# A change to a kernel

A Trainium2 kernel in Tile for eight cores. Each change is traced through the code before it is run; then its result is given, and at the end why.

## The inputs

From the reference program:

~~~python
D_MODEL = 1024
BATCH = 1
SEQ = 1024
DEPTH = 1
N_HEADS = 8
HEAD_DIM = 64
N_KV_HEADS = 2
GROUP = N_HEADS // N_KV_HEADS
ATTN_WIDTH = N_HEADS * HEAD_DIM
KV_WIDTH = 2 * N_KV_HEADS * HEAD_DIM
N_NSA_BRANCHES = 3
CMP_BLOCK = 32
CMP_STRIDE = 16
CMP_HIDDEN = 64
SEL_BLOCK = 64
SEL_TOP_N = 16
WINDOW = 512
Q_BLOCK = 128
POOL_GROUPS = 4
POOL_GROUP_DIM = 128
POOL_WIDTH = POOL_GROUPS * POOL_GROUP_DIM
POOL_WINDOWS = (2, 4, 8, 16)
N_MIXERS = 2
D_FF = 4 * D_MODEL
IN_WIDTH = ATTN_WIDTH + N_NSA_BRANCHES * KV_WIDTH + N_NSA_BRANCHES * N_HEADS + POOL_WIDTH + N_MIXERS * D_MODEL
EPS = 1e-6
NEG = -1e30
FORCE = 1e6
kernel_name = "nsa_pool_gated_hybrid"
_drawn_inputs = setup_float32
def setup_float32(seed: int = 0) -> dict:
    key = jax.random.key(0)
    ks = jax.random.split(key, 16)
    def nrm(k, shape, fan_in):
        return jax.random.normal(k, shape, jnp.float32) * (fan_in ** -0.5)
    def gain(k, shape):
        return 1.0 + 0.02 * jax.random.normal(k, shape, jnp.float32)
    return {
        "x": jax.random.normal(ks[0], (BATCH, SEQ, D_MODEL), jnp.float32),
        "norm1_g": gain(ks[1], (DEPTH, D_MODEL)),
        "w_in": nrm(ks[2], (DEPTH, D_MODEL, IN_WIDTH), D_MODEL),
        "cmp_pe": 0.02 * jax.random.normal(ks[3], (DEPTH, 2, CMP_BLOCK, HEAD_DIM), jnp.float32),
        "cmp_w1": nrm(ks[4], (DEPTH, 2, CMP_BLOCK, HEAD_DIM, CMP_HIDDEN), CMP_BLOCK * HEAD_DIM),
        "cmp_w2": nrm(ks[5], (DEPTH, 2, CMP_HIDDEN, HEAD_DIM), CMP_HIDDEN),
        "w_attn_proj": nrm(ks[6], (DEPTH, ATTN_WIDTH, D_MODEL), ATTN_WIDTH),
        "w_pool": nrm(ks[7], (DEPTH, POOL_GROUPS, POOL_GROUP_DIM, POOL_GROUP_DIM), POOL_GROUP_DIM),
        "pool_scale": gain(ks[8], (DEPTH, POOL_WIDTH)),
        "w_pool_proj": nrm(ks[9], (DEPTH, POOL_WIDTH, D_MODEL), POOL_WIDTH),
        "w_out": nrm(ks[10], (DEPTH, D_MODEL, D_MODEL), D_MODEL),
        "norm2_g": gain(ks[11], (DEPTH, D_MODEL)),
        "w_ff1": nrm(ks[12], (DEPTH, D_MODEL, D_FF), D_MODEL),
        "w_ff2": nrm(ks[13], (DEPTH, D_FF, D_MODEL), D_FF),
        "final_g": gain(ks[14], (D_MODEL,)),
    }
def setup_float32(seed=0):
    import zlib
    import numpy as np
    out = dict(_drawn_inputs(seed))
    spreads = {}
    factors = {'norm1_g': 4.742,
     'cmp_pe': 200.0,
     'pool_scale': 18.338,
     'norm2_g': 13.312,
     'final_g': 23.653}
    for name, (base, spread) in spreads.items():
        noise = np.random.default_rng([zlib.crc32(name.encode()), seed]).standard_normal(out[name].shape)
        drawn = base * np.exp(spread * noise) if base else spread * noise
        out[name] = __import__('jax').numpy.asarray(drawn.astype(out[name].dtype))
    for name, factor in factors.items():
        out[name] = (out[name] * factor).astype(out[name].dtype)
    return out
def setup_inputs():
    return {k: jnp.asarray(v).astype(jnp.bfloat16) for k, v in setup_float32(0).items()}
~~~

## The kernel

This version passes the check below. Parts that the changes do not touch are left out, as marked.

~~~python
from concourse import mybir
import concourse.bass as bass
from concourse.kernels.custom_comms.operand import DstId, remote_transfer
from concourse.libnrt import (
    TRN2_NUM_CORES_PER_NODE as NODE,
    PhysicalAddress,
    get_dma_mask_from_physical,
    logical_to_physical_core_id,
)
BF = mybir.dt.bfloat16
F32 = mybir.dt.float32
ALU = mybir.AluOpType
ACT = mybir.ActivationFunctionType
AX = mybir.AxisListType
ALL = [list(range(8))]
NEGM = -1e30
def input_shard_spec():
    return {"x": (None, ("core_a", "core_b", "hbm"), None)}
def kernel(tc, ins, outs):
    nc = tc.nc
    x_d = ins["x"][0]
    w_in_d = ins["w_in"][0].rearrange("(ko p) c -> p ko c", p=128)
    out_d = outs[0][0]
    from contextlib import ExitStack
    with ExitStack() as es:
        sb = es.enter_context(tc.sbuf_pool(name="sb", bufs=1))
        wp = es.enter_context(tc.sbuf_pool(name="wp", bufs=5))
        pb = es.enter_context(tc.psum_pool(name="pb", bufs=2))
        pm = es.enter_context(tc.psum_pool(name="pm", bufs=2))
        po = es.enter_context(tc.psum_pool(name="po", bufs=1))
        pf = es.enter_context(tc.psum_pool(name="pf", bufs=1))
        e1s = es.enter_context(ExitStack())
        e1 = e1s.enter_context(tc.sbuf_pool(name="e1", bufs=1))
        def big():
            return pb.tile([128, 1024], F32, name="big")
        def mm1(dt=F32):
            if dt == BF:
                return pm.tile([128, 1024], BF, name="mm1")
            return pm.tile([128, 512], F32, name="mm1")
        def one(pool, name, dt=F32):
            return pool.tile([128, 1024 if dt == BF else 512], dt, name=name)
        chain = []
        gate = []
        def sync_dep(inst, on, why):
            tc.add_manual_dep(inst.ins, on.ins.name,
                              mybir.DependencyInfo(mybir.DependencyClass.Sync, mybir.DependencyReason.DATA),
                              reason=why)
        def load(out, in_, depth=2):
            i = nc.sync.dma_start(out=out, in_=in_)
            if len(chain) >= depth:
                sync_dep(i, chain[-depth], "load pacing")
            if gate:
                sync_dep(i, gate.pop(), "exchange first")
            chain.append(i)
            return i
        pool_order = ExitStack()
        pool_order.enter_context(tc.manual_schedule(engines={mybir.EngineType.Pool}))
        zeros = sb.tile([128, 512], BF, name="zeros")
        nc.vector.memset(zeros[:], 0.0)
        warm = sb.tile([128, 1], F32, name="warm")
        nc.scalar.activation(warm[:], zeros[:, 0:1], ACT.Tanh)
        x_sb = sb.tile([128, 1024], BF, name="x_sb")
        nc.sync.dma_start(out=x_sb[:], in_=x_d)
        gv = e1.tile([20, 128], BF, name="gv")
        nc.sync.dma_start(out=gv[0:8, :], in_=ins["norm1_g"][0].rearrange("(a b) -> a b", b=128))
        wa = e1.tile([128, 8, 1304], BF, name="wa")
        for c0, c1 in ((512, 768), (768, 1152), (0, 256), (256, 512), (1152, 1304)):
            load(wa[:, :, c0:c1], w_in_d[:, :, c0:c1], depth=9)
        nc.sync.dma_start(out=gv[8:16, :], in_=ins["norm2_g"][0].rearrange("(a b) -> a b", b=128))
        nc.sync.dma_start(out=gv[16:20, :], in_=ins["pool_scale"][0].rearrange("(a b) -> a b", b=128))
        pe_sb = e1.tile([32, 2, 64], BF, name="pe_sb")
        nc.sync.dma_start(out=pe_sb[:], in_=ins["cmp_pe"][0].rearrange("b l d -> l b d"))
        wpi = sb.tile([128, 8, 512], BF, name="wpi")
# ... lines 74 to 80 stand in the diff
        ident = sb.tile([128, 128], BF, name="ident")
        ones = sb.tile([128, 128], BF, name="ones")
        mhalf = sb.tile([128, 1], F32, name="mhalf")
        nc.gpsimd.memset(mhalf[:], -0.5)
        nc.gpsimd.memset(ones[:], 1.0)
        nc.gpsimd.affine_select(out=ident[:], in_=ones[:], pattern=[[-1, 128]], compare_op=ALU.is_equal,
                                fill=0.0, base=0, channel_multiplier=1)
        gT = sb.tile([128, 20], F32, name="gT")
        t = mm1(BF)
        nc.tensor.transpose(t[:, 0:8], gv[0:8, :], ident[0:8, 0:8])
        nc.vector.tensor_copy(gT[:, 0:8], t[:, 0:8])
        def rms_rstd(src, name, pool):
            sq = pool.tile([128, 1024], BF, name="sq_junk")
            ss = pool.tile([128, 2], F32, name=f"ss_{name}")
            nc.scalar.activation(sq[:, 0:512], src[:, 0:512], ACT.Square, scale=1.0 / 32, accum_out=ss[:, 0:1])
            nc.vector.scalar_tensor_tensor(sq[:, 512:1024], src[:, 512:1024], 1.0 / 1024, src[:, 512:1024],
                                           op0=ALU.mult, op1=ALU.mult, accum_out=ss[:, 1:2])
            r = pool.tile([128, 1], F32, name=f"rs_{name}")
            nc.vector.tensor_scalar(r[:], ss[:, 0:1], ss[:, 1:2], 1e-6, op0=ALU.add, op1=ALU.add)
            nc.gpsimd.tensor_tensor(r[:], r[:], mhalf[:], op=ALU.pow)
            return r
        def norm_T(src, gcol, name, pool, hpool):
            r = rms_rstd(src, name, pool)
            xs = pool.tile([128, 1024], BF, name=f"xs_{name}")
            nc.vector.tensor_scalar(xs[:], src, r[:], None, op0=ALU.mult)
            hT = hpool.tile([128, 8, 128], BF, name=f"hT_{name}")
            ta = mm1(BF)[:, 0:640].rearrange("p (a b) -> p a b", a=5)
            tb = mm1(BF)[:, 0:384].rearrange("p (a b) -> p a b", a=3)
            for k in range(8):
                nc.tensor.transpose(ta[:, k, :] if k < 5 else tb[:, k - 5, :], xs[:, k * 128:(k + 1) * 128], ident[:])
            nc.vector.tensor_tensor(hT[:, 0:5, :], ta, gT[:, gcol:gcol + 5].unsqueeze(2).to_broadcast([128, 5, 128]),
                                    op=ALU.mult)
# ... lines 113 to 119 stand in the diff
        aug = e1.tile([128, 3, 8, 64], BF, name="aug")
        ci = e1.tile([1, 2, 64], F32, name="ci")
        caug = e1.tile([64, 64], BF, name="caug")
        zc = e1.tile([64, 1024], BF, name="zc")
        nc.vector.memset(aug[:], 0.0)
        nc.vector.memset(QK[64:128, :, 0, :], 0.0)
        nc.vector.memset(zc[:], 0.0)
        nc.gpsimd.iota(ii[:, :, 0], pattern=[[128, 8]], base=0, channel_multiplier=0,
                       allow_small_or_imprecise_dtypes=True)
        nc.gpsimd.iota(ii[:, :, 1], pattern=[[0, 8]], base=0, channel_multiplier=1,
                       allow_small_or_imprecise_dtypes=True)
# ... lines 131 to 136 stand in the diff
            nc.gpsimd.memset(aug[:, k, :, 32 + 8 * (k - 1):40 + 8 * (k - 1)], 1.0)
        hT = norm_T(x_sb[:], 0, "n1", e1, sb)
        nc.gpsimd.iota(ci[:, 0, :], pattern=[[128, 8], [0, 8]], base=0, channel_multiplier=0,
                       allow_small_or_imprecise_dtypes=True)
        nc.gpsimd.iota(ci[:, 1, :], pattern=[[0, 8], [16, 8]], base=31, channel_multiplier=0,
# ... lines 142 to 150 stand in the diff
            for k in range(8):
                nc.tensor.matmul(t[:, n * 128:(n + 1) * 128], lhsT=cols(k), rhs=hT[:, k, :],
                                 start=(k == 0), stop=(k == 7))
            return t[:, n * 128:(n + 1) * 128]
# ... lines 155 to 158 left out
        Cc = e1.tile([128, 2, 128], BF, name="Cc")
        for half in range(2):
            t = proj_T(one(po, "ops") if half else one(pf, "fill"), 0, cols(512 + 128 * half))
            for g in range(2):
                put(half, Cc[half * 64:half * 64 + 64, g, :], t[g * 64:g * 64 + 64])
        for g in range(2):
            nc.vector.tensor_copy(Csend[:, 4 * g:4 * g + 4, :], Cc[:, g, :].unsqueeze(1).to_broadcast([128, 4, 128]))
        Kc = e1.tile([64, 2, 2, 128], BF, name="Kc")
        for br in range(2):
            t = proj_T(mm1(), 0, cols(768 + 256 * br))
# ... lines 169 to 175 stand in the diff
            for n in range(2):
                c = a * 256 + n * 128
                proj_T(t, n, cols(c))
            tv = t[:, 0:256].rearrange("p (a b) -> p a b", a=2)
# ... lines 180 to 186 stand in the diff
        for br in range(2):
            t = one(po, "ops") if br else one(pf, "fill")
            c, n = ((896, 128), (1152, 152))[br]
            for k in range(8):
                nc.tensor.matmul(t[:, 0:n], lhsT=hT[:, k, :], rhs=wa[:, k, c:c + n], start=(k == 0), stop=(k == 7))
            if br:
                nc.scalar.activation(gth[:], t[:, 128:152], ACT.Tanh, scale=0.5)
            for g in range(2):
                lastN = put(br, Nsend[:, 4 * g:4 * g + 4, br * 65:br * 65 + 64],
                            t[:, g * 64:(g + 1) * 64].unsqueeze(1).to_broadcast([128, 4, 64]))
# ... lines 197 to 203 stand in the diff
            cc.remote_dma_broadcast_einops(QK[0:64].rearrange("p r a b -> p r (a b)"),
                                           Tsend[:].rearrange("p r a b -> p r (a b)"),
                                           remote_sem=cc.sems[2], rearrange=pat)
            cc.remote_dma_broadcast_einops(N[:], Nsend[:], remote_sem=cc.sems[1], rearrange=pat)
# ... lines 208 to 243 stand in the diff
            for j in range(8):
                nc.tensor.transpose(tv[64:128, j, :], aug[:, k, j, :], ident[:])
            put(k == 2, statq[64:128, :, :] if k == 0 else QK[64:128, :, k, :], tv[64:128])
        cib = e1.tile([1, 2, 64], BF, name="cib")
        nc.vector.tensor_copy(cib[:], ci[:])
        t = one(pf, "fill", BF)
        nc.tensor.transpose(t[:, 0:20], gv[:], ident[0:20, 0:20])
        nc.vector.tensor_copy(gT[:, 8:20], t[:, 8:20])
        peT = sb.tile([128, 32], BF, name="peT")
        t = one(pf, "fill", BF)
        nc.tensor.transpose(t[:, 0:32], pe_sb[:].rearrange("l b d -> l (b d)"), ident[0:32, 0:32])
        nc.vector.tensor_copy(peT[:], t[:, 0:32])
        t = one(po, "ops")
        for k in range(2):
            nc.tensor.matmul(t[0:64, k:k + 1], lhsT=cib[0:1, k, :], rhs=ones[0:1, 0:1], start=True, stop=True)
        nc.vector.tensor_copy(caug[:, 0:2], t[0:64, 0:2])
# ... lines 260 to 288 stand in the diff
            for v in range(2):
                nc.gpsimd.affine_select(out=bm[:, g, v, :], in_=bm[:, g, v, :], pattern=[[1, 128]],
                                        compare_op=ALU.is_ge, fill=0.0, base=0, channel_multiplier=-1)
# ... lines 292 to 309 stand in the diff
            for q in range(4):
# ... lines 311 to 321 stand in the diff
                load(w[:, q * 2:(q + 1) * 2, :], src_fn(q))
            return w
        wo = load_big(lambda q: ins["w_out"][0].rearrange("(ko p) c -> p ko c", p=128)[:, q * 2:q * 2 + 2, :])
        f1v = ins["w_ff1"][0].rearrange("(ko p) c -> p ko c", p=128)
        f2v = ins["w_ff2"][0].rearrange("(j p) c -> p j c", p=128)
        wf1 = [load_big(lambda q, m=m: f1v[:, q * 2:q * 2 + 2, m * 1024:(m + 1) * 1024]) for m in range(4)]
        fg = sb.tile([128, 1024], BF, name="fg")
        load(fg[:], ins["final_g"][:].unsqueeze(0).to_broadcast([128, 1024]))
        wf2 = [wp.tile([128, 8, 1024], BF, name="wbig") for _ in range(4)]
        for h in range(2):
            for m in range(4):
                for q in range(2):
                    load(wf2[m][:, q * 4:q * 4 + 4, h * 512:(h + 1) * 512],
                         f2v[:, m * 8 + q * 4:m * 8 + q * 4 + 4, h * 512:(h + 1) * 512])
        e1s.close()
        e2s = es.enter_context(ExitStack())
        e2 = e2s.enter_context(tc.sbuf_pool(name="e2", bufs=1, reuse_waits="tile"))
# ... lines 339 to 344 stand in the diff
                for b in range(2):
                    p = slice(b * 64, b * 64 + 64)
                    nc.tensor.matmul(t[p, 0:63], lhsT=w1[p, l, :], rhs=Cf[p, l:l + 993:16], start=(l == 0),
                                     stop=(l == 31))
            hx = e2.tile([128, 64], F32, name="hx")
            nc.scalar.activation(hx[:, 0:63], t[:, 0:63], ACT.Identity, bias=peb[:])
            h2_ = e2.tile([128, 64], F32, name="h2_")
            nc.vector.tensor_tensor(h2_[:, 0:63], hx[:, 0:63], hx[:, 0:63], op=ALU.mult)
            nc.vector.tensor_scalar(h2_[:, 0:63], h2_[:, 0:63], 0.044715, 1.0, op0=ALU.mult, op1=ALU.add)
            nc.vector.tensor_tensor(h2_[:, 0:63], h2_[:, 0:63], hx[:, 0:63], op=ALU.mult)
            nc.scalar.activation(h2_[:, 0:63], h2_[:, 0:63], ACT.Tanh, scale=0.7978845608028654)
            nc.vector.scalar_tensor_tensor(hg[:, 0:63], h2_[:, 0:63], 1.0, hx[:, 0:63], op0=ALU.add, op1=ALU.mult)
        def compress_out():
            t = one(po, "ops")
            nc.tensor.matmul(t[0:64, 0:64], lhsT=w2[0:64, :], rhs=hg[0:64, :], start=True, stop=True)
            nc.vector.tensor_scalar(KC[0:64, :], t[0:64, 0:64], 0.5, None, op0=ALU.mult)
            t = one(po, "ops")
            for z in range(2):
                nc.tensor.matmul(t[z * 64:z * 64 + 64, 0:64], lhsT=hg[64:128, :], rhs=w2[64:128, :], start=True,
                                 stop=True)
            nc.vector.tensor_scalar(VC[:, 0:64], t[:, 0:64], 0.5, None, op0=ALU.mult)
        slope = sb.tile([128, 1], F32, name="slope")
        nc.vector.tensor_copy(slope[64:68, :], N[64:68, 0, 133:134])
        nc.vector.tensor_scalar(QK[64:68, :, 0, :], statq[64:68], slope[64:68, :], None, op0=ALU.mult)
# ... lines 369 to 371 left out
        def cmp_attn():
            S = big()
            for i in range(8):
                sl = S[:, i * 64:(i + 1) * 64]
                nc.tensor.matmul(sl, lhsT=QK[0:68, i, 0, :], rhs=KC[0:68, :], start=True, stop=False)
                nc.tensor.matmul(sl, lhsT=cmask[:, i * 128:(i + 1) * 128], rhs=ident[0:64, 0:64], start=False,
                                 stop=True)
            Sv = S[:, 0:512].rearrange("p (a b) -> p a b", a=8)
            mc = e2.tile([128, 8], F32, name="mc")
            nc.vector.tensor_reduce(mc[:], Sv, axis=AX.X, op=ALU.max)
            nc.vector.tensor_scalar(mc[:], mc[:], -1e20, None, op0=ALU.max)
            sc = e2.tile([128, 8, 64], F32, name="sc")
# ... lines 384 to 394 stand in the diff
                nc.tensor.matmul(ob[z][:, i // 2, 0:65], lhsT=PcT[z * 64:z * 64 + 64, i // 2, :],
                                 rhs=VC[z * 64:z * 64 + 64, :], start=True, stop=True)
            rc = e2.tile([128, 8], F32, name="rc")
            for z in range(2):
                nc.vector.tensor_scalar(rc[:, z::2], ob[z][:, :, 64], 1e-30, None, op0=ALU.max)
            nc.vector.reciprocal(rc[:], rc[:])
            nc.vector.tensor_tensor(rc[:], rc[:], N[:, :, 130], op=ALU.mult)
            for z in range(2):
                nc.vector.tensor_tensor(ocw[:, z::2, :], ob[z][:, :, 0:64],
                                        rc[:, z::2].unsqueeze(2).to_broadcast([128, 4, 64]), op=ALU.mult)
        def max_pass(hf):
            for jj in range(2):
                i = hf * 2 + jj
                for br in range(2):
                    k0 = 0 if br == 0 else max(0, i - 4)
                    S = big()
                    n = i + 1 - k0
                    for c0 in range(0, n, 4):
                        cn = min(4, n - c0)
                        last = c0 + cn == n
                        edge = br == 1 and c0 == 0 and i >= 4
                        nc.tensor.matmul(S[:, c0 * 128:(c0 + cn) * 128], lhsT=QK[0:KR, i, 0, :],
                                         rhs=QK[0:KR, k0 + c0:k0 + c0 + cn, 1 + br, :], start=True,
                                         stop=not (last or edge))
                        if last:
                            nc.tensor.matmul(S[:, (n - 1) * 128:n * 128], lhsT=ident[:], rhs=tri[:], start=False,
                                             stop=not edge)
                        if edge:
                            nc.tensor.matmul(S[:, 0:128], lhsT=ident[:], rhs=edg[:], start=False, stop=True)
                    nc.vector.tensor_reduce(mx[hf][:, br, i:i + 1], S[:, 0:n * 128], axis=AX.X, op=ALU.max)
                    yield
            nm = sb.tile([128, 16], BF, name=f"nm{hf}")
            nc.vector.tensor_scalar(nm[:], mx[hf][:].rearrange("p a b -> p (a b)"), -1e20, -1.0, op0=ALU.max,
                                    op1=ALU.mult)
            t = mm1(BF)
            nc.tensor.transpose(t[96:112, 0:128], nm[:], ident[:], tile_position=(0, 96))
            nc.vector.tensor_tensor(
                QK[96:112, hf * 2:hf * 2 + 2, 0, :],
                t[96:112, 0:128].unsqueeze(1).to_broadcast([16, 2, 128]),
                dsel[96:112, hf * 2:hf * 2 + 2].unsqueeze(2).to_broadcast([16, 2, 128]), op=ALU.mult)
            yield
        wsum = []
        last_pv = [None]
        def exp_pass(hf):
            q_lo = hf * 2
            got = []
            for br in range(2):
# ... lines 442 to 457 left out
                for b0, bk in enumerate(banks):
                    S = mm1()
# ... lines 460 to 479 left out
            ops = one(po, "ops")
# ... lines 481 to 500 left out
        def flush(eng=nc.gpsimd):
            while wsum:
                q_lo, wt = wsum.pop(0)
                eng.tensor_tensor(o_all[:, q_lo:q_lo + 2, :], wt[:, :, 0, :], ocw[:, q_lo:q_lo + 2, :],
                                        op=ALU.add)
        th = sb.tile([128, 2, 8, 128], BF, name="th")
        def merge_gate(m, c4):
# ... lines 508 to 514 left out
            nc.scalar.activation(th[:, m, c4 * 4:c4 * 4 + 4, :].rearrange("p a b -> p (a b)"), t[:], ACT.Tanh,
                                 scale=0.5)
        bb = sb.tile([128, 8, 128], BF, name="bb")
        def pool_branch():
# ... lines 519 to 532 left out
            nc.vector.tensor_tensor(yp[:], t[:].rearrange("p (a b) -> p a b", a=4),
                                    gT[:, 16:20].unsqueeze(2).to_broadcast([128, 4, 128]), op=ALU.mult)
            for q in range(2):
                t = one(pf, "fill")
                for c in range(4):
                    for g in range(4):
                        nc.tensor.matmul(t[:, c * 128:(c + 1) * 128], lhsT=wpp[:, g, (q * 4 + c) * 128:(q * 4 + c + 1) * 128],
                                         rhs=yp[:, g, :], start=(g == 0), stop=(g == 3))
                yield
                nc.vector.scalar_tensor_tensor(bb[:, q * 4:q * 4 + 4, :], th[:, 1, q * 4:q * 4 + 4, :], 1.0,
                                               t[:].rearrange("p (a b) -> p a b", a=4), op0=ALU.add, op1=ALU.mult)
        def run(*streams):
            streams = [iter(x) for x in streams]
            while streams:
                for x in list(streams):
                    if next(x, run) is run:
                        streams.remove(x)
        def some(x, n):
            for _ in range(n):
                if next(x, run) is run:
# ... lines 553 to 582 stand in the diff
        omf = om[:].rearrange("p a b -> p (a b)")
        for g in range(4):
            nc.tensor.transpose(tv[:, g, :], omf[:, g * 128:(g + 1) * 128], ident[:])
        nc.vector.tensor_copy(oT[:], tv)
        yT = lt.tile([128, 8, 128], BF, name="yT")
        for q in range(2):
            t = mm1()
            tv = t[:].rearrange("p (a b) -> p a b", a=4)
            for c in range(4):
                for g in range(4):
                    nc.tensor.matmul(tv[:, c, :], lhsT=wap[:, g, (q * 4 + c) * 128:(q * 4 + c + 1) * 128],
                                     rhs=oT[:, g, :], start=(g == 0), stop=(g == 3))
            ya = lt.tile([128, 4, 128], BF, name=f"ya{q}")
            nc.vector.scalar_tensor_tensor(ya[:], th[:, 0, q * 4:q * 4 + 4, :], 1.0, tv, op0=ALU.add, op1=ALU.mult)
            nc.vector.tensor_tensor(yT[:, q * 4:q * 4 + 4, :], ya[:], bb[:, q * 4:q * 4 + 4, :], op=ALU.add)
        pc = ((0, 512), (512, 768), (768, 1024))
        xp = [one(po, "ops"), one(pf, "fill"), big()]
        for p, (c0, c1) in zip(xp, pc):
            nc.tensor.matmul(p[:, 0:c1 - c0], lhsT=two[:], rhs=x_sb[:, c0:c1], start=True, stop=False)
# ... lines 602 to 607 left out
        for n, (p, (c0, c1)) in enumerate(zip(xp, pc)):
# ... lines 609 to 615 left out
              pb.tile([128, 2048], BF, name="big")[:, 0:256].rearrange("p (a b) -> p a b", a=2)]
# ... lines 617 to 624 left out
        for p, (c0, c1) in zip(xp, pc):
            nc.scalar.activation(x2[:, c0:c1], p[:, 0:c1 - c0], ACT.Copy, scale=0.5)
        def sumsq(src, n, out, eng):
            sq = lt.tile([128, 512], BF, name="sqj")
            if eng is nc.scalar:
                nc.scalar.activation(sq[:, 0:n], src, ACT.Square, scale=1.0 / 32, accum_out=out)
            else:
                nc.vector.scalar_tensor_tensor(sq[:, 0:n], src, 1.0 / 1024, src, op0=ALU.mult, op1=ALU.mult,
                                               accum_out=out)
        ss2 = lt.tile([128, 2], F32, name="ss2")
        r2 = lt.tile([128, 1], F32, name="r2")
        for q in range(2):
            sumsq(x2[:, q * 512:(q + 1) * 512], 512, ss2[:, q:q + 1], nc.vector)
        nc.vector.tensor_scalar(r2[:], ss2[:, 0:1], ss2[:, 1:2], 1e-6, op0=ALU.add, op1=ALU.add)
        nc.vector.reciprocal(r2[:], r2[:])
        fT = lt.tile([128, 32, 128], BF, name="fT")
        for j4 in range(8):
            t = mm1()
# ... lines 643 to 646 left out
                for k in range(8):
                    nc.tensor.matmul(t[:, jj * 128:(jj + 1) * 128], lhsT=w[:, k, c:c + 128], rhs=h2T[:, k, :],
                                     start=(k == 0), stop=(k == 7))
            fr = lt.tile([128, 512], BF, name=f"fr{j4 % 2}")
# ... lines 651 to 661 stand in the diff
                                 stop=(j == 31))
            nc.vector.scalar_tensor_tensor(x3[:, c0:c1], acc[:, 0:c1 - c0], r2[:], x2[:, c0:c1], op0=ALU.mult,
# ... lines 664 to 684 stand in the diff
                phys = nodes[arm.node_id_4 & 1]
                lg = phys.index(arm.pa.phys)
                r = lg % 8
# ... lines 688 to 705 stand in the diff
~~~

## The check

Each version is built for the chip and then run in the instruction-level simulator with its race detector on. The run must end, and the outputs must be finite and agree with the reference within bounds. A version can fail by a data race, a semaphore race, a deadlock, NaN or inf, wrong values, a read of memory that it has not written, or a refusal by the build. The simulator fills memory that was never written with NaN and refuses most reads of bytes that still belong to an earlier tile. Tile gives a tile its slot at its first write; tiles of one tag take their slots in the order in which the code first writes them, while other ready work may be reordered; a deadlock over slots is found when the kernel is built.

## Change 1, to the kernel above

~~~diff
--- before.py
+++ after.py
@@ -74,7 +74,6 @@
         w1 = sb.tile([128, 32, 64], BF, name="w1")
         w2 = sb.tile([128, 64], BF, name="w2")
         w1v = ins["cmp_w1"][0].rearrange("b l d h -> b d l h")
-        load(w1[0:64, :, :], w1v[0], depth=3)
         wt_ps = mm1()
         for _ in range(14):
             nc.tensor.matmul(wt_ps[:], lhsT=zeros[:, 0:128], rhs=zeros[:], start=True, stop=True)
@@ -113,7 +112,7 @@
             for k in range(5, 8):
                 nc.scalar.activation(hT[:, k, :], tb[:, k - 5, :], ACT.Copy, scale=gT[:, gcol + k:gcol + k + 1])
             return hT
-        Nsend = e1.tile([128, 8, 136], BF, name="Nsend")
+        Nsend = e1.tile([128, 8, 144], BF, name="Nsend")
         QK = sb.tile([128, 8, 3, 128], BF, name="QK")
         KC = sb.tile([128, 64], BF, name="KC")
         ii = e1.tile([128, 8, 2], F32, name="ii")
@@ -131,6 +130,10 @@
         nc.gpsimd.memset(Nsend[:], 1.0)
         for s in range(8):
             nc.gpsimd.memset(Nsend[:, s, 133:134], 2.0 ** -(s + 1))
+        nc.gpsimd.memset(Nsend[:, :, 134:144], 0.0)
+        for s in range(8):
+            c = 133 + s if s else 142
+            nc.gpsimd.memset(Nsend[:, s, c:c + 1], 1.0)
         nc.gpsimd.memset(aug[:, 0, :, 0:2], 1.0)
         for k in (1, 2):
             nc.gpsimd.memset(aug[:, k, :, 2:4], 1.0)
@@ -142,9 +145,27 @@
                        allow_small_or_imprecise_dtypes=True)
         nc.gpsimd.memset(caug[:], 0.0)
         nc.gpsimd.memset(caug[:, 2:4], 1.0)
-        pid = nc.gpsimd.partition_id()
-        prev = nc.gpsimd.snap((pid + 7) % 8)
-        nz = nc.gpsimd.snap((pid + 7) // 8)
+        tri = sb.tile([128, 128], BF, name="tri")
+        nc.gpsimd.affine_select(out=tri[:], in_=zeros[:, 0:128], pattern=[[-1, 128]], compare_op=ALU.is_ge,
+                                fill=NEGM, base=0, channel_multiplier=1)
+        edg = sb.tile([128, 128], BF, name="edg")
+        nc.gpsimd.affine_select(out=edg[:], in_=zeros[:, 0:128], pattern=[[1, 128]], compare_op=ALU.is_gt,
+                                fill=NEGM, base=0, channel_multiplier=-1)
+        dsel = sb.tile([128, 8], BF, name="dsel")
+        nc.gpsimd.memset(dsel[:], 0.0)
+        for b in range(2):
+            nc.gpsimd.affine_select(out=dsel[96:112, :], in_=dsel[96:112, :], pattern=[[-1, 8]],
+                                    compare_op=ALU.not_equal, fill=1.0, base=-8 * b, channel_multiplier=1)
+        cmask = sb.tile([64, 1024], BF, name="cmask")
+        nc.gpsimd.affine_select(out=cmask[:], in_=zc[:], pattern=[[1, 1024]], compare_op=ALU.is_ge,
+                                fill=NEGM, base=-31, channel_multiplier=-16)
+        VC = sb.tile([128, 65], BF, name="VC")
+        nc.gpsimd.memset(VC[:, 64:65], 1.0)
+        mx = [sb.tile([128, 2, 8], F32, name=f"mx{i}") for i in range(4)]
+        for i in range(4):
+            nc.gpsimd.memset(mx[i][:], 0.0)
+        two = sb.tile([128, 128], BF, name="two")
+        nc.gpsimd.tensor_scalar(two[:], ident[:], 2.0, None, op0=ALU.mult)
         Tsend = e1.tile([64, 8, 3, 128], BF, name="Tsend")
         Csend = e1.tile([128, 8, 128], BF, name="Csend")
         def proj_T(t, n, cols):
@@ -169,7 +190,7 @@
             for g in range(2):
                 put(br, Kc[:, g, br, :], t[g * 64:g * 64 + 64])
         for g in range(2):
-            nc.vector.tensor_copy(Tsend[:, 4 * g:4 * g + 4, 1:3, :],
+            lastK = nc.vector.tensor_copy(Tsend[:, 4 * g:4 * g + 4, 1:3, :],
                                   Kc[:, g, :, :].unsqueeze(1).to_broadcast([64, 4, 2, 128]))
         for a in range(2):
             t = big()
@@ -180,7 +201,7 @@
             for z in range(2):
                 dst = Tsend[:, 4 * a + z:4 * a + 4:2, 0, :]
                 if a:
-                    lastT = nc.scalar.activation(dst, tv[z * 64:z * 64 + 64], ACT.Copy, scale=0.125)
+                    nc.scalar.activation(dst, tv[z * 64:z * 64 + 64], ACT.Copy, scale=0.125)
                 else:
                     nc.vector.tensor_scalar(dst, tv[z * 64:z * 64 + 64], 0.125, None, op0=ALU.mult)
         gth = e1.tile([128, 24], F32, name="gth")
@@ -197,7 +218,7 @@
         lastN = nc.vector.tensor_scalar(Nsend[:, :, 130:133], gth[:].rearrange("p (h b) -> p h b", b=3), 0.5, 0.5,
                                         op0=ALU.mult, op1=ALU.add)
         C = sb.tile([128, 8, 128], BF, name="C")
-        N = sb.tile([128, 8, 136], BF, name="N")
+        N = sb.tile([128, 8, 144], BF, name="N")
         with tc.collective(replica_groups=ALL, shared_outs=[QK[0:64], C[:], N[:]], sems=3) as cc:
             pat = "R p S f -> S p R f"
             cc.remote_dma_broadcast_einops(C[:], Csend[:], remote_sem=cc.sems[0], rearrange=pat)
@@ -208,36 +229,22 @@
             cc.wait_inc(cc.sems[0], 16, acquire=[C[:]])
             cc.wait_inc(cc.sems[2], 16, acquire=[QK[0:64]])
             cc.wait_inc(cc.sems[1], 16, acquire=[N[:]])
+        gate.append(lastK)
+        load(w1[0:64, :, :], w1v[0], depth=9)
         gate.append(lastN)
-        load(w1[64:128, :, :], w1v[1])
-        load(w2[:], ins["cmp_w2"][0].rearrange("b h e -> (b h) e"))
+        load(w1[64:128, :, :], w1v[1], depth=9)
+        load(w2[:], ins["cmp_w2"][0].rearrange("b h e -> (b h) e"), depth=9)
         for q in range(2):
-            load(wpi[:, q * 4:q * 4 + 4, :], w_in_d[:, q * 4:q * 4 + 4, 1304:1816])
-        tri = sb.tile([128, 128], BF, name="tri")
-        nc.gpsimd.affine_select(out=tri[:], in_=zeros[:, 0:128], pattern=[[-1, 128]], compare_op=ALU.is_ge,
-                                fill=NEGM, base=0, channel_multiplier=1)
-        edg = sb.tile([128, 128], BF, name="edg")
-        nc.gpsimd.affine_select(out=edg[:], in_=zeros[:, 0:128], pattern=[[1, 128]], compare_op=ALU.is_gt,
-                                fill=NEGM, base=0, channel_multiplier=-1)
-        dsel = sb.tile([128, 8], BF, name="dsel")
-        nc.gpsimd.memset(dsel[:], 0.0)
-        for b in range(2):
-            nc.gpsimd.affine_select(out=dsel[96:112, :], in_=dsel[96:112, :], pattern=[[-1, 8]],
-                                    compare_op=ALU.not_equal, fill=1.0, base=-8 * b, channel_multiplier=1)
-        cmask = sb.tile([64, 1024], BF, name="cmask")
-        nc.gpsimd.affine_select(out=cmask[:], in_=zc[:], pattern=[[1, 1024]], compare_op=ALU.is_ge,
-                                fill=NEGM, base=-31, channel_multiplier=-16)
-        VC = sb.tile([128, 65], BF, name="VC")
-        nc.gpsimd.memset(VC[:, 64:65], 1.0)
-        mx = [sb.tile([128, 2, 8], F32, name=f"mx{i}") for i in range(4)]
-        for i in range(4):
-            nc.gpsimd.memset(mx[i][:], 0.0)
-        two = sb.tile([128, 128], BF, name="two")
-        nc.gpsimd.tensor_scalar(two[:], ident[:], 2.0, None, op0=ALU.mult)
+            load(wpi[:, q * 4:q * 4 + 4, :], w_in_d[:, q * 4:q * 4 + 4, 1304:1816], depth=3)
         statq = sb.tile([128, 8, 128], BF, name="statq")
         nc.vector.tensor_scalar(aug[:, 0, :, 2:4], ii[:], -1.0, None, op0=ALU.mult)
         for k in (1, 2):
             nc.vector.tensor_copy(aug[:, k, :, 0:2], ii[:])
+        pool_order.close()
+        pe_order = ExitStack()
+        pe_order.enter_context(tc.manual_schedule(engines={mybir.EngineType.PE}))
+        pool_order = ExitStack()
+        pool_order.enter_context(tc.manual_schedule(engines={mybir.EngineType.Pool}))
         for k in range(3):
             t = mm1(BF)
             tv = t[:].rearrange("p (a b) -> p a b", a=8)
@@ -260,29 +267,35 @@
         t = one(po, "ops", BF)
         nc.tensor.transpose(t[64:128, 0:64], caug[:], ident[0:64, 0:64])
         nc.vector.tensor_copy(KC[64:128, :], t[64:128, 0:64])
-        t = big()
-        for b in range(2):
-            p = slice(b * 64, b * 64 + 64)
-            for l in range(32):
-                nc.tensor.matmul(t[p, 64:65], lhsT=w1[p, l, :], rhs=peT[p, l:l + 1], start=(l == 0), stop=(l == 31))
-        peb = sb.tile([128, 1], F32, name="peb")
-        nc.vector.tensor_copy(peb[:], t[:, 64:65])
+        wt_ps = big()
+        for _ in range(8):
+            nc.tensor.matmul(wt_ps[:, 0:512], lhsT=zeros[:, 0:128], rhs=zeros[:], start=True, stop=True)
         u = sb.tile([128, 512], BF, name="u")
-        t = one(pf, "fill")
-        for k in range(8):
-            nc.tensor.matmul(t[:], lhsT=hT[:, k, :], rhs=wpi[:, k, :], start=(k == 0), stop=(k == 7))
-        nc.vector.tensor_copy(u[:], t[:])
         uall = sb.tile([128, 8, 512], BF, name="uall")
-        with tc.collective(replica_groups=ALL, shared_outs=[uall[96:128]], sems=1) as cc:
-            cc.remote_dma_broadcast_einops(uall[96:128], u[96:128], remote_sem=cc.sems[0], repeat="R p f -> S p R f")
-            cc.wait_inc(cc.sems[0], 16, acquire=[uall[96:128]])
+        uh = sb.tile([128, 512], BF, name="uh")
+        def u_proj():
+            t = one(pf, "fill")
+            for h in range(2):
+                for k in range(h * 4, h * 4 + 4):
+                    nc.tensor.matmul(t[:], lhsT=hT[:, k, :], rhs=wpi[:, k, :], start=(k == 0), stop=(k == 7))
+                yield
+            nc.vector.tensor_copy(u[:], t[:])
+            with tc.collective(replica_groups=ALL, shared_outs=[uall[96:128]], sems=1) as cc:
+                cc.remote_dma_broadcast_einops(uall[96:128], u[96:128], remote_sem=cc.sems[0],
+                                               repeat="R p f -> S p R f")
+                cc.wait_inc(cc.sems[0], 16, acquire=[uall[96:128]])
+            hs = uall
+            for R in range(8):
+                nc.gpsimd.tensor_scalar(hs[96:128, R, :], uall[96:128, R, :], self_[96:128, R:R + 1], None, op0=ALU.mult)
+            nc.gpsimd.tensor_tensor(hs[96:128, 0:4, :], hs[96:128, 0:4, :], hs[96:128, 4:8, :], op=ALU.add)
+            nc.gpsimd.tensor_tensor(hs[96:128, 0:2, :], hs[96:128, 0:2, :], hs[96:128, 2:4, :], op=ALU.add)
+            nc.gpsimd.tensor_tensor(uh[96:128, :], hs[96:128, 0, :], hs[96:128, 1, :], op=ALU.add)
         WIN = (2, 4, 8, 16)
         rec = sb.tile([128, 16], BF, name="rec")
         for c in range(16):
             nc.gpsimd.memset(rec[:, c:c + 1], 1.0 / (c + 1))
         bm = sb.tile([128, 4, 2, 128], BF, name="bm")
-        bh2 = sb.tile([128, 4, 2, 128], BF, name="bh2")
-        nc.gpsimd.memset(bh2[96:128], 0.0)
+        bhs = sb.tile([128, 4, 128], BF, name="bhs")
         for g, w in enumerate(WIN):
             nc.gpsimd.memset(bm[:, g, :, :], 1.0 / w)
             nc.gpsimd.tensor_copy(bm[:, g, 0, 0:w], rec[:, 0:w])
@@ -292,18 +305,19 @@
                 nc.gpsimd.affine_select(out=bm[:, g, v, :], in_=bm[:, g, v, :], pattern=[[-1, 128]],
                                         compare_op=ALU.is_ge, fill=0.0, base=w - 1, channel_multiplier=1)
                 nc.gpsimd.tensor_tensor(bm[:, g, v, :], bm[:, g, v, :], ident[:], op=ALU.subtract)
-            nc.gpsimd.memset(bh2[96:128, g, 1, :], 1.0 / w)
-            nc.gpsimd.affine_select(out=bh2[96:128, g, 1, :], in_=bh2[96:128, g, 1, :], pattern=[[-1, 128]],
+            nc.gpsimd.memset(bhs[96:128, g, :], 1.0 / w)
+            nc.gpsimd.affine_select(out=bhs[96:128, g, :], in_=bhs[96:128, g, :], pattern=[[-1, 128]],
                                     compare_op=ALU.is_ge, fill=0.0, base=w - 1 - 32, channel_multiplier=1)
         bms = sb.tile([128, 4, 128], BF, name="bms")
-        bhs = sb.tile([128, 4, 128], BF, name="bhs")
-        uh = sb.tile([128, 512], BF, name="uh")
-        nc.gpsimd.tensor_copy(bms[:], bm[:, :, bass.ds(nz, 1), :])
-        nc.gpsimd.tensor_copy(bhs[96:128], bh2[96:128, :, bass.ds(nz, 1), :])
-        nc.gpsimd.tensor_copy(uh[96:128, :], uall[96:128, bass.ds(prev, 1), :])
+        self_ = sb.tile([128, 9], F32, name="self_")
+        nc.gpsimd.tensor_copy(self_[:], N[:, 0, 134:143])
+        nc.gpsimd.tensor_tensor(bm[:, :, 0, :], bm[:, :, 0, :], bm[:, :, 1, :], op=ALU.subtract)
+        nc.gpsimd.tensor_scalar(bm[:, :, 0, :], bm[:, :, 0, :], self_[:, 8:9], None, op0=ALU.mult)
+        nc.gpsimd.tensor_tensor(bms[:], bm[:, :, 0, :], bm[:, :, 1, :], op=ALU.add)
         pool_order.close()
         wpl = sb.tile([128, 4, 128], BF, name="wpl")
-        wpl_load = lambda: load(wpl[:], ins["w_pool"][0].rearrange("g c d -> c g d"))
+        wpp = sb.tile([128, 4, 1024], BF, name="wpp")
+        wap = sb.tile([128, 4, 1024], BF, name="wap")
         wmg = []
         for m in (1, 0):
             w = wp.tile([128, 8, 1024], BF, name="wbig")
@@ -311,11 +325,14 @@
                 c = 1816 + m * 1024 + q * 256
                 load(w[:, :, q * 256:(q + 1) * 256], w_in_d[:, :, c:c + 256])
             wmg.append(w)
-        wpl_load()
-        wpp = sb.tile([128, 4, 1024], BF, name="wpp")
-        load(wpp[:], ins["w_pool_proj"][0].rearrange("(g c) d -> c g d", c=128))
-        wap = sb.tile([128, 4, 1024], BF, name="wap")
-        load(wap[:], ins["w_attn_proj"][0].rearrange("(g c) d -> c g d", c=128))
+            if m:
+                load(wpl[:], ins["w_pool"][0].rearrange("g c d -> c g d"))
+                for q in range(2):
+                    load(wpp[:, q * 2:q * 2 + 2, :],
+                         ins["w_pool_proj"][0].rearrange("(g c) d -> c g d", c=128)[:, q * 2:q * 2 + 2, :])
+        for q in range(2):
+            load(wap[:, q * 2:q * 2 + 2, :],
+                 ins["w_attn_proj"][0].rearrange("(g c) d -> c g d", c=128)[:, q * 2:q * 2 + 2, :])
         def load_big(src_fn, name="wbig"):
             w = wp.tile([128, 8, 1024], BF, name=name)
             for q in range(4):
@@ -339,6 +356,14 @@
         Cf = C[:].rearrange("p r t -> p (r t)")
         hg = e2.tile([128, 64], BF, name="hg")
         nc.vector.memset(hg[:, 63:64], 0.0)
+        peb = sb.tile([128, 1], F32, name="peb")
+        def pe_bias():
+            t = one(po, "ops")
+            for b in range(2):
+                p = slice(b * 64, b * 64 + 64)
+                for l in range(32):
+                    nc.tensor.matmul(t[p, 64:65], lhsT=w1[p, l, :], rhs=peT[p, l:l + 1], start=(l == 0), stop=(l == 31))
+            nc.vector.tensor_copy(peb[:], t[:, 64:65])
         def compress_mm():
             t = one(po, "ops")
             for l in range(32):
@@ -384,11 +409,15 @@
             nc.vector.tensor_tensor(sc[:], Sv, mc[:].unsqueeze(2).to_broadcast([128, 8, 64]), op=ALU.subtract)
             Pc = e2.tile([128, 512], BF, name="Pc")
             nc.scalar.activation(Pc[:], sc[:].rearrange("p a b -> p (a b)"), ACT.Exp)
-            t = one(po, "ops", BF)
+            yield
+            yield
+            yield
+            t = mm1(BF)
             for a in range(4):
                 nc.tensor.transpose(t[:, a * 128:(a + 1) * 128], Pc[:, a * 128:(a + 1) * 128], ident[:])
             PcT = e2.tile([128, 4, 128], BF, name="PcT")
             nc.vector.tensor_copy(PcT[:].rearrange("p a b -> p (a b)"), t[:, 0:512])
+            yield
             ob = [big()[:, 0:512].rearrange("p (a b) -> p a b", a=4) for _ in range(2)]
             for i in range(8):
                 z = i % 2
@@ -553,30 +582,33 @@
                     return
                 yield
         def fillers():
+            yield from u_proj()
             yield from merge_gate(1, 0)
             yield from merge_gate(1, 1)
             yield from pool_branch()
             yield from merge_gate(0, 0)
             yield from merge_gate(0, 1)
-        with tc.manual_schedule(engines={mybir.EngineType.PE}):
-            fill = fillers()
-            compress_mm()
-            run(max_pass(0))
-            run(max_pass(1), exp_pass(0))
-            compress_out()
-            run(max_pass(2), exp_pass(1), some(fill, 2))
-            cmp_attn()
-            run(max_pass(3), exp_pass(2), some(fill, 6))
-            flush()
-            run(exp_pass(3), some(fill, 6))
-            flush(nc.vector)
-            run(fill)
+        fill = fillers()
+        m0 = max_pass(0)
+        run(some(m0, 4))
+        pe_bias()
+        compress_mm()
+        run(m0)
+        run(max_pass(1), exp_pass(0), some(fill, 3))
+        compress_out()
+        run(max_pass(2), exp_pass(1), some(fill, 2))
+        run(max_pass(3), exp_pass(2), cmp_attn(), some(fill, 6))
+        flush()
+        run(exp_pass(3), some(fill, 6))
+        flush(nc.vector)
         om = sb.tile([128, 8, 64], BF, name="om")
         with tc.collective(replica_groups=ALL, shared_outs=[om[:]], sems=1) as cc:
             cc.remote_dma_broadcast_einops(om[:], o_all[:], remote_sem=cc.sems[0], rearrange="R p S f -> S p R f")
             cc.wait_inc(cc.sems[0], 16, acquire=[om[:]])
         e2s.close()
         lt = es.enter_context(tc.sbuf_pool(name="lt", bufs=1, reuse_waits="tile"))
+        run(fill)
+        pe_order.close()
         oT = lt.tile([128, 4, 128], BF, name="oT")
         t = mm1(BF)
         tv = t[:, 0:512].rearrange("p (a b) -> p a b", a=4)
@@ -651,11 +683,11 @@
             nc.scalar.activation(fr[:], t[:], ACT.Relu)
             nc.vector.tensor_tensor(fT[:, j4 * 4:j4 * 4 + 4, :].rearrange("p a b -> p (a b)"), fr[:], fr[:], op=ALU.mult)
         x3 = lt.tile([128, 1024], F32, name="x3")
-        xg = lt.tile([128, 1024], F32, name="xg")
-        of = lt.tile([128, 1024], BF, name="of")
         ss3 = lt.tile([128, 4], F32, name="ss3")
-        r3 = lt.tile([128, 2], F32, name="r3")
-        for n, (c0, c1) in enumerate(((0, 512), (512, 896), (896, 1024))):
+        PC = ((0, 512), (512, 896), (896, 1024))
+        xg = [lt.tile([128, c1 - c0 + (2 if c1 == 1024 else 0)], BF, name=f"xg{c0}") for c0, c1 in PC]
+        last = xg[2][:, 128:130].bitcast(F32)
+        for n, (c0, c1) in enumerate(PC):
             acc = big()
             for j in range(32):
                 nc.tensor.matmul(acc[:, 0:c1 - c0], lhsT=fT[:, j, :], rhs=wf2[j // 8][:, j % 8, c0:c1], start=(j == 0),
@@ -664,21 +696,14 @@
                                            op1=ALU.add)
             if n < 2:
                 sumsq(x3[:, c0:c1], c1 - c0, ss3[:, n:n + 1], nc.scalar)
-                nc.gpsimd.tensor_tensor(xg[:, c0:c1], x3[:, c0:c1], fg[:, c0:c1], op=ALU.mult)
             else:
-                nc.vector.tensor_scalar(r3[:, 0:1], ss3[:, 0:1], ss3[:, 1:2], 1e-6, op0=ALU.add, op1=ALU.add)
-                sumsq(x3[:, c0:c1], 128, ss3[:, 2:3], nc.vector)
-        nc.vector.tensor_tensor(r3[:, 0:1], r3[:, 0:1], ss3[:, 2:3], op=ALU.add)
-        nc.gpsimd.tensor_tensor(r3[:, 1:2], r3[:, 0:1], mhalf[:], op=ALU.pow)
-        nc.scalar.activation(of[:, 0:384], xg[:, 0:384], ACT.Copy, scale=r3[:, 1:2])
-        nc.vector.tensor_scalar(of[:, 384:512], xg[:, 384:512], r3[:, 1:2], None, op0=ALU.mult)
-        nc.vector.tensor_scalar(of[:, 512:896], xg[:, 512:896], r3[:, 1:2], None, op0=ALU.mult)
-        nc.vector.scalar_tensor_tensor(of[:, 896:1024], x3[:, 896:1024], r3[:, 1:2], fg[:, 896:1024], op0=ALU.mult,
-                                       op1=ALU.mult)
-        outr = out_d.rearrange("(r p) f -> p r f", r=8)
-        nc.sync.dma_start(out=outr[:, 0, :], in_=of[:])
-        ev = wp.tile([128, 2, 8, 512], BF, name="wbig")
+                nc.vector.tensor_scalar(ss3[:, 3:4], ss3[:, 0:1], ss3[:, 1:2], 1e-6, op0=ALU.add, op1=ALU.add)
+                sumsq(x3[:, c0:c1], 128, ss3[:, 2:3], nc.scalar)
+            nc.vector.tensor_tensor(xg[n][:, 0:c1 - c0], x3[:, c0:c1], fg[:, c0:c1], op=ALU.mult)
+        nc.vector.tensor_tensor(last, ss3[:, 3:4], ss3[:, 2:3], op=ALU.add)
+        ev = lt.tile([128, 8, 1032], BF, name="ev")
         nc.gpsimd.memset(ev[:], 0.0)
+        evp = [ev[:, :, 0:512], ev[:, :, 512:896], ev[:, :, 896:1026]]
         nodes = [[logical_to_physical_core_id(lg, par, trn_type="TRN2") for lg in range(NODE)] for par in range(2)]
         with tc.collective(replica_groups=ALL, shared_outs=[ev[:]], sems=3) as cc:
             for arm in tc.SwitchCoreId([mybir.EngineType.Pool], n=NODE if nodes[0] == nodes[1] else 4 * NODE):
@@ -688,18 +713,26 @@
                 masks = [get_dma_mask_from_physical(phys[lg - r + q], phys[lg - r]) for q in range(8)]
                 if r:
                     pa = PhysicalAddress.from_phys(phys[lg - r])
-                    for h in range(2):
+                    for h in range(3):
                         cc.remote_dma_fused([remote_transfer(
                             dst_ids=[DstId(rid=pa.rid, pnc=pa.pnc)], dma_engine_mask=masks[r],
-                            remote_sem=cc.sems[0 if r < 4 else 1 + h].sem, src=of[:, h * 512:(h + 1) * 512],
-                            dst=ev[:, h, r, :])])
+                            remote_sem=cc.sems[h].sem, src=xg[h][:], dst=evp[h][:, r, :])])
                 else:
-                    n = [bin(m).count("1") for m in masks]
+                    n = sum(bin(m).count("1") for m in masks[1:])
                     cc.wait_entry_barrier(synchronizes=[ev[:]])
-                    cc.wait_inc(cc.sems[0], 2 * sum(n[1:4]), acquire=[ev[:, :, 1:4, :]])
-                    cc.wait_inc(cc.sems[1], sum(n[4:8]), acquire=[ev[:, 0, 4:8, :]])
-                    cc.wait_inc(cc.sems[2], sum(n[4:8]), acquire=[ev[:, 1, 4:8, :]])
-        for h in range(2):
-            nc.sync.dma_start(out=outr[:, 1:4, h * 512:(h + 1) * 512], in_=ev[:, h, 1:4, :])
-        for h in range(2):
-            nc.sync.dma_start(out=outr[:, 4:8, h * 512:(h + 1) * 512], in_=ev[:, h, 4:8, :])
+                    for h in range(3):
+                        cc.wait_inc(cc.sems[h], n, acquire=[evp[h][:, 1:8, :]])
+        for h, (c0, c1) in enumerate(PC):
+            nc.vector.tensor_copy(ev[:, 0, c0:c0 + xg[h].shape[1]], xg[h][:])
+        rs = lt.tile([128, 8], F32, name="rs")
+        nc.vector.tensor_copy(rs[:], ev[:, :, 1024:1026].bitcast(F32)[:, :, 0])
+        nc.gpsimd.tensor_tensor(rs[:], rs[:], mhalf[:].to_broadcast([128, 8]), op=ALU.pow)
+        outr = out_d.rearrange("(r p) f -> p r f", r=8)
+        ob = wp.tile([128, 8, 1024], BF, name="wbig")
+        for r in range(8):
+            if r % 4 == 1:
+                nc.scalar.activation(ob[:, r, :], ev[:, r, 0:1024], ACT.Copy, scale=rs[:, r:r + 1])
+            else:
+                nc.vector.tensor_scalar(ob[:, r, :], ev[:, r, 0:1024], rs[:, r:r + 1], None, op0=ALU.mult)
+            if r % 2:
+                nc.sync.dma_start(out=outr[:, r - 1:r + 1, :], in_=ob[:, r - 1:r + 1, :])
~~~

### Trace

1. Hunks in order.
- `w1[0:64]` load moves to after the exchange.
- `Nsend` and `N` go from 136 to 144 columns, with new memsets of columns 134:144.
- `partition_id`, `prev` and `nz` go; `tri`, `edg`, `dsel`, `cmask`, `VC`, `mx`, `two` are built earlier on Pool.
- `lastK` replaces `lastT`; w1, w2 and wpi get new depths and gates.
- A PE manual schedule opens early, and Pool's is closed and reopened.
- The `peb` matmuls become `pe_bias` on po "ops"; the u projection becomes generator `u_proj` on pf "fill"; 8 warm-up matmuls go into a `big`.
- `bh2` goes; `bhs`, `bms` and `uh` come from `self_`.
- wpl, wpp and wap loads are split and reordered.
- `cmp_attn` gets yields and an `mm1` transpose tile; the run sequence changes, and `run(fill)` follows `e2s.close()`.
- Tail: three bf16 `xg` tiles, `ev` in lt with 1032 columns, three sems, and the norm applied after the gather into `ob`.

2. Do the new `Nsend` columns collide? Column 133 holds `2.0 ** -(s + 1)`. The zero fill covers 134 to 143, then `c = 133 + s if s else 142`: s=0 gives 142, s=1 gives 134, s=4 gives 137, s=7 gives 140. None is 133, so `slope` keeps its source.

3. Does `self_` select the right core? Under `R p S f -> S p R f`, core S holds at `N[:, 0, f]` core 0's slot S. `self_` copies 134:143, nine values. Core 1 has index 0 set, core 4 index 3, core 7 index 6: the previous core each time. Core 0 has only index 8. The removed `(pid + 7) // 8` gave 0 on core 0 and 1 elsewhere; `bms = (bm0 - bm1) * self_8 + bm1` gives the same pick. On core 0 `uh` is 0, replacing the zero half of `bh2`. Agreed.

4. Is `uall` read where unwritten? Only partitions 96:128 are touched, after `cc.wait_inc(cc.sems[0], 16, acquire=[uall[96:128]])`. The products are in place on the same partitions, and the sums of one nonzero term are exact. `self_` is bound before the first `next(fill)`, and its write precedes in the code.

5. Do moved Pool builders read later data? `zeros`, `ident` and `zc` are all written above the new place. `lastT` has no reader left in the printed lines. Whether unseen lines read `prev` or `nz` cannot be seen.

6. Can the loads stall? The five wa loads make the chain length 5; w1a, w1b and w2 at depth 9 see 5, 6 and 7, so no pacing. wpi at depth 3 waits for w1a, then w1b. `lastK` and `lastN` need only wa, x, gv and compute, all loaded earlier. No cycle shows.

7. Can PSUM slots deadlock? `run(some(m0, 4))` uses the four br/jj yields of `max_pass(0)`; `pe_bias` then `compress_mm` take po in turn. `u_proj` holds pf over two yields, and the next printed pf users are later fillers. In `cmp_attn` the `S` readers stand before its first yield; the `mm1` tile is copied at once, and the two `ob` tiles are written and read with no yield between. `ocw` finishes inside `run(...)`, before `flush()`. The bodies of `exp_pass` and `merge_gate` are left out.

8. Context order: the first `pool_order` closes, PE opens, Pool opens, Pool closes, then PE closes after `run(fill)`. This is nested. Fillers after `e2s.close()` use printed tiles from sb; the pool branch's unseen allocations cannot be judged.

9. Space: printed sb tiles come to about 78.5 KB, wp to 81,920 bytes, and printed lt tiles to about 45.3 KB with `ev` at 16,512. That is near 205.8 KB against about 213 KB usable. Unseen tiles prevent a full total, so no finding.

10. Tail operands: `last` is bytes 256 to 260 of `xg[2]`, 4-byte aligned. `ev` rows are 2064 bytes, so column 1024 starts at 2048 + 2064r, aligned. `ss3[:, 3:4]` and `ss3[:, 2:3]` are written before `last` is formed.

11. Semaphores: each sender issues one transfer per h onto `cc.sems[h]`. The removed code counted one transfer as the bit count of its mask, and `n = sum(... masks[1:])` adds senders 1 to 7 for each sem. A single wait takes each full sum. It closes.

12. What do the receivers hold? In an arm with r nonzero, the destination is `PhysicalAddress.from_phys(phys[lg - r])`, the rank 0 core. Rank 0 receives slots 1 to 7. Ranks 1 to 7 receive nothing, so their `ev` is what `nc.gpsimd.memset(ev[:], 0.0)` left.

13. The code after the collective has no arm around it, so every core runs it. `nc.vector.tensor_copy(ev[:, 0, c0:...], xg[h][:])` fills slot 0 only. On rank 3, `rs` is copied from columns 1024:1026: slot 0 has a positive mean square plus 1e-6, and slots 1 to 7 have 0.0.

14. Then `nc.gpsimd.tensor_tensor(rs[:], rs[:], mhalf..., op=ALU.pow)` raises 0.0 to -0.5 in seven of eight columns: a division by zero, infinity. Does an epsilon shield it? The 1e-6 is added into `ss3[:, 3:4]` at the sender, before the exchange, so the zero slots never get it. The Trainium skill does not say what pow returns at zero; the arithmetic value is infinite.

15. Next, r=1 on ScalarE: `ob[:, 1, :] = Copy(0 * inf)`, and r=2 on VectorE likewise: 0 times infinity is NaN. These rows go to `outr[:, r - 1:r + 1, :]` on ranks 1 to 7. Before the change the same cores stored plain zeros there, which were finite. On rank 0 all eight slots are filled, and its output is right.

16. The `ob` slot in wp is the twelfth `wbig`; it takes one freed from wf1 or wf2 after their matmuls. No further fault.

17. Weighing: selection, semaphores and printed slot orders close. The infinity on ranks 1 to 7 is certain on every schedule, arising in `rs` and becoming NaN in `ob` and those cores' outputs. The forecast is a non-finite failure; a pass would need only rank 0's output to be looked at. Space with unseen tiles is a lesser doubt.

Verdict before the run: it produces NaN or inf (chance of passing: 20 in 100).

### Result

The version produced NaN or inf.

~~~text
concourse.bass_interp.WorkerFailure: Worker process crashed during simulation: 2 (exit code 1), 3 (exit code 1), 5 (exit code 1), 6 (exit code 1)
Worker 2 raised bass_rust.NonfiniteError: rs_3444 has 128 nonfinite elements, 100%
(The other workers' errors are in this exception's `raised`, and on stderr.)
~~~

## Trying a fix

Steps 13 to 15 found this fault. `rs_3444` is `rs` on worker 2, a non-root core; the 128 elements, 100%, match one column `rs[:, r:r + 1]` with r of 1 or more. A floor of 1e-6 before pow spares received values, which already include 1e-6.

~~~diff
--- before.py
+++ after.py
@@ -724,7 +724,8 @@
                         cc.wait_inc(cc.sems[h], n, acquire=[evp[h][:, 1:8, :]])
         for h, (c0, c1) in enumerate(PC):
-            nc.vector.tensor_copy(ev[:, 0, c0:c0 + xg[h].shape[1]], xg[h][:])
+            nc.vector.tensor_copy(ev[:, 0, c0:c1], xg[h][:, 0:c1 - c0])
+        nc.vector.tensor_copy(ev[:, 0, 1024:1026].bitcast(F32), last)
         rs = lt.tile([128, 8], F32, name="rs")
-        nc.vector.tensor_copy(rs[:], ev[:, :, 1024:1026].bitcast(F32)[:, :, 0])
+        nc.vector.tensor_scalar(rs[:], ev[:, :, 1024:1026].bitcast(F32)[:, :, 0], 1e-6, None, op0=ALU.max)
         nc.gpsimd.tensor_tensor(rs[:], rs[:], mhalf[:].to_broadcast([128, 8]), op=ALU.pow)
         outr = out_d.rearrange("(r p) f -> p r f", r=8)
~~~

Empty slots now give 1e-6 to the power -0.5, about 1000, and zero rows stay zero; filled slots keep their values. A hidden second fault is also closed: the slot 0 copy read halves of the fp32 `last` as bf16, where low bits can form NaN. No space or semaphore count changes. The remaining risks are left-out code and the bf16 exchange's accuracy, so a pass is likely. Chance of passing: 80 in 100.

The patched version produced NaN or inf.

~~~text
concourse.bass_interp.WorkerFailure: Worker process crashed during simulation: 5 (exit code 1), 7 (exit code 1)
Worker 5 raised bass_rust.NonfiniteError: xg896_1722 has 1 nan elements, 0.006009615384615385%
(The other workers' errors are in this exception's `raised`, and on stderr.)
~~~

### A second try, on top of the first

The first fault is gone, and another one that it could hide now shows. `xg896_1722` is `xg[2]`, 128 partitions by 130 bf16 columns, 16,640 elements; one NaN is the printed 0.00601 percent. Change 1 stores an fp32 mean square in columns 128:130 through `last`, then sends `xg[h][:]` as bf16. Its low half holds mantissa bits, which can have all eight bf16 exponent bits set: NaN, though the fp32 is finite. The first patch mended the slot 0 copy, which no longer reads those columns as bf16, but left the transfer. A repair must send two ordinary bf16 numbers: the rounded mean square and its remainder. Both are finite on every core, and the receiver adds them. The slot 0 copy can then take the whole row again.

~~~diff
--- before.py
+++ after.py
@@ -687,5 +687,4 @@
         PC = ((0, 512), (512, 896), (896, 1024))
         xg = [lt.tile([128, c1 - c0 + (2 if c1 == 1024 else 0)], BF, name=f"xg{c0}") for c0, c1 in PC]
-        last = xg[2][:, 128:130].bitcast(F32)
         for n, (c0, c1) in enumerate(PC):
             acc = big()
@@ -701,5 +700,7 @@
                 sumsq(x3[:, c0:c1], 128, ss3[:, 2:3], nc.scalar)
             nc.vector.tensor_tensor(xg[n][:, 0:c1 - c0], x3[:, c0:c1], fg[:, c0:c1], op=ALU.mult)
-        nc.vector.tensor_tensor(last, ss3[:, 3:4], ss3[:, 2:3], op=ALU.add)
+        nc.vector.tensor_tensor(ss3[:, 3:4], ss3[:, 3:4], ss3[:, 2:3], op=ALU.add)
+        nc.vector.tensor_copy(xg[2][:, 128:129], ss3[:, 3:4])
+        nc.vector.tensor_tensor(xg[2][:, 129:130], ss3[:, 3:4], xg[2][:, 128:129], op=ALU.subtract)
         ev = lt.tile([128, 8, 1032], BF, name="ev")
         nc.gpsimd.memset(ev[:], 0.0)
@@ -724,8 +725,8 @@
                         cc.wait_inc(cc.sems[h], n, acquire=[evp[h][:, 1:8, :]])
         for h, (c0, c1) in enumerate(PC):
-            nc.vector.tensor_copy(ev[:, 0, c0:c1], xg[h][:, 0:c1 - c0])
-        nc.vector.tensor_copy(ev[:, 0, 1024:1026].bitcast(F32), last)
+            nc.vector.tensor_copy(ev[:, 0, c0:c0 + xg[h].shape[1]], xg[h][:])
         rs = lt.tile([128, 8], F32, name="rs")
-        nc.vector.tensor_scalar(rs[:], ev[:, :, 1024:1026].bitcast(F32)[:, :, 0], 1e-6, None, op0=ALU.max)
+        nc.vector.tensor_tensor(rs[:], ev[:, :, 1024], ev[:, :, 1025], op=ALU.add)
+        nc.vector.tensor_scalar(rs[:], rs[:], 1e-6, None, op0=ALU.max)
         nc.gpsimd.tensor_tensor(rs[:], rs[:], mhalf[:].to_broadcast([128, 8]), op=ALU.pow)
         outr = out_d.rearrange("(r p) f -> p r f", r=8)
~~~

No bf16 view of raw fp32 bits remains, so the transfer and copy read only finite numbers. The two parts keep about 16 significant bits, far finer than the bf16 output. Empty slots sum to 0.0 and are floored at 1e-6, so their rows stay zero. Tile sizes, transfers and semaphore counts stay the same. What remains is the accuracy of the bf16 exchange and any fault behind this one; neither looks likely. Chance of passing: 88 in 100.

The patched version passed the check.

The run confirms the two patches together; the patched version was not run on a chip. Together they cure both faults for the check. The second gives up the exact fp32 mean square for about 16 significant bits. Two statements were wrong. The first forecast's "A hidden second fault is also closed" missed the transfer. In the second cause, "A repair must send two ordinary bf16 numbers" is too strong: an fp32 transfer of that value would also avoid the bf16 reading.

## Why change 1 failed

The first rule is arithmetic in the code: a root or reciprocal applied after a gather also runs on slots that were never received, and zero has no finite inverse root. The earlier kernel applied the root before sending, so unfilled slots were only stored, as zeros.

The second rule comes from the runs: the low half of an fp32 number can be a NaN when read as bf16, and a `remote_dma_fused` transfer typed bf16 has its source checked as bf16. The earlier kernel sent only finished outputs in `of` and kept its statistics in the fp32 tiles `ss3` and `r3`.

Rank 0 alone gathers all eight slots. Nothing computed from `rs` is sent to it, so the infinities on the other ranks cannot reach its result.

On a chip. Only the checker objects to this; by the code and the pages no harm to the result on a chip follows (not run).

The trace in hindsight. The forecast was right. Steps 12 to 15 decided it: sends reach rank 0 only, and the zero slots go through pow. The runs settle for the simulator the doubt in step 14 about pow at zero. Those steps condemn all of ranks 1 to 7, while the first message lists only workers 2, 3, 5 and 6 and does not say why the other condemned ranks are missing.

The trace named no second fault, and the runs showed one. Step 10 checked the alignment and order of `last`, and left open how its bits read as bf16 in the transfer. Step 16's "No further fault" is therefore false.

Step 9 is false: "printed sb tiles come to about 78.5 KB" should be 75,254 bytes, and "printed lt tiles to about 45.3 KB" should be 39,104, since `x2` and `h2T` have no printed declaration. With wp the printed sum is 196,278, not "near 205.8 KB". The run reached simulation, so space did not refuse the version.

Step 1 is false in three items, none of which bears on the faults. `bhs` does not come from `self_`: it is built by a memset and an `affine_select`, and only `bms` and `uh` use `self_`. The w2 and wpi loads get a new depth but no gate, since `lastK` and `lastN` are popped by the two w1 loads. The wpl load is moved but not split.

Steps 5, 7, 8 and 9 left parts open on left-out lines; the patched version passed with those lines unchanged.

To carry over. When a normalisation moves from before a gather to after it, check on every core what fill value the unreceived slots carry into the root or reciprocal; a zero fill that was harmless as data becomes infinite there. When an fp32 value rides in a bf16 tile, check every access that reads its halves as bf16, the transfer included.
